# Weight staging of the dense and expert MLP phase: raw chunks loaded into the low-part buffers, double-buffered

A Trainium2 kernel in raw Bass, reviewed for correctness before it was run.

## The reference

~~~python
import jax, jax.numpy as jnp
from jax import lax
import numpy as np
D_MODEL = 1024
BATCH = 1
SEQ = 1024
DEPTH = 2
GRID_W = 64
CTX_LEN = 256
EPS = 1e-6
NEG_INF = -1e30
HEAD_DIM = 64
N_Q_HEADS = (D_MODEL // 2) // HEAD_DIM
N_KV_HEADS = N_Q_HEADS // 4
Q_GROUP = N_Q_HEADS // N_KV_HEADS
WINDOW = 128
BLOCK = 128
ROPE_BASE = 10000.0
ATT_WIDTH = N_Q_HEADS * HEAD_DIM
KV_WIDTH = N_KV_HEADS * HEAD_DIM
GM_WIDTH = D_MODEL // 2
GM_GROUPS = 8
GM_GROUP_DIM = GM_WIDTH // GM_GROUPS
CHUNK = 128
Q_END = ATT_WIDTH
KV_END = Q_END + 2 * KV_WIDTH
IN_WIDTH = KV_END + 2 * GM_WIDTH
MIX_WIDTH = ATT_WIDTH + GM_WIDTH
POOL_SIZES = (2, 4, 8, 16)
POOL_GROUPS = len(POOL_SIZES)
POOL_GROUP_DIM = D_MODEL // POOL_GROUPS
D_FF_DENSE = 256 * ((8 * D_MODEL // 3 + 255) // 256)
N_EXPERTS = 8
TOP_K = 2
D_FF_EXPERT = 7 * D_MODEL // 2
N_EVEN = (DEPTH + 1) // 2
N_ODD = DEPTH // 2
kernel_name = "hybrid_window_gmlp_pool_moe_dit"
def _rms_normalize(x):
    xf = x.astype(jnp.float32)
    y = xf * lax.rsqrt(jnp.mean(xf * xf, axis=-1, keepdims=True) + EPS)
    return y.astype(x.dtype)
def _modulate(x, shift, scale):
    return _rms_normalize(x) * (1 + scale) + shift
def _axial_rope_tables(n_tokens):
    rows = n_tokens // GRID_W
    row_pos = jnp.repeat(jnp.arange(rows, dtype=jnp.float32), GRID_W)
    col_pos = jnp.tile(jnp.arange(GRID_W, dtype=jnp.float32), rows)
    axis_dim = HEAD_DIM // 2
    inv_freq = ROPE_BASE ** (-jnp.arange(0, axis_dim, 2, dtype=jnp.float32) / axis_dim)
    ang = jnp.stack([row_pos[:, None] * inv_freq, col_pos[:, None] * inv_freq], axis=1)
    return jnp.cos(ang), jnp.sin(ang)
def _apply_axial_rope(t, cos, sin):
    shp = t.shape
    tr = t.reshape(shp[:-1] + (2, 2, HEAD_DIM // 4))
    t1, t2 = tr[..., 0, :], tr[..., 1, :]
    cs = cos[:, None].astype(t.dtype)
    sn = sin[:, None].astype(t.dtype)
    out = jnp.stack([t1 * cs - t2 * sn, t2 * cs + t1 * sn], axis=-2)
    return out.reshape(shp)
def _softmax_with_sink(scores, sink_l):
    m = jnp.maximum(jnp.max(scores, axis=-1, keepdims=True), sink_l)
    p = jnp.exp(scores - m)
    return p / (jnp.sum(p, axis=-1, keepdims=True) + jnp.exp(sink_l - m))
def _window_attention_with_context(q, k, v, kc, vc, sink):
    B, S = q.shape[0], q.shape[1]
    nb = S // BLOCK
    qb = q.reshape(B, nb, BLOCK, N_KV_HEADS, Q_GROUP, HEAD_DIM) * (HEAD_DIM ** -0.5)
    def band(t):
        tp = jnp.pad(t, ((0, 0), (BLOCK, BLOCK), (0, 0), (0, 0)))
        tp = tp.reshape(B, nb + 2, BLOCK, N_KV_HEADS, HEAD_DIM)
        return jnp.concatenate([tp[:, :-2], tp[:, 1:-1], tp[:, 2:]], axis=2)
    kb, vb = band(k), band(v)
    qpos = jnp.arange(nb)[:, None, None] * BLOCK + jnp.arange(BLOCK)[None, :, None]
    kpos = (jnp.arange(nb)[:, None, None] - 1) * BLOCK + jnp.arange(3 * BLOCK)[None, None, :]
    mask = (jnp.abs(kpos - qpos) <= WINDOW) & (kpos >= 0) & (kpos < S)
    s_loc = jnp.einsum('bnqhgd,bnkhd->bnhgqk', qb, kb).astype(jnp.float32)
    s_loc = jnp.where(mask[None, :, None, None], s_loc, NEG_INF)
    s_ctx = jnp.einsum('bnqhgd,bchd->bnhgqc', qb, kc).astype(jnp.float32)
    scores = jnp.concatenate([s_loc, s_ctx], axis=-1)
    sink_l = sink.astype(jnp.float32).reshape(1, 1, N_KV_HEADS, Q_GROUP, 1, 1)
    p = _softmax_with_sink(scores, sink_l).astype(v.dtype)
    out = (jnp.einsum('bnhgqk,bnkhd->bnqhgd', p[..., :3 * BLOCK], vb)
           + jnp.einsum('bnhgqc,bchd->bnqhgd', p[..., 3 * BLOCK:], vc))
    return out.reshape(B, S, ATT_WIDTH)
def _context_attention(qc, kc, vc, sink):
    B, L = qc.shape[0], qc.shape[1]
    qg = qc.reshape(B, L, N_KV_HEADS, Q_GROUP, HEAD_DIM) * (HEAD_DIM ** -0.5)
    s = jnp.einsum('blhgd,bchd->bhglc', qg, kc).astype(jnp.float32)
    sink_l = sink.astype(jnp.float32).reshape(1, N_KV_HEADS, Q_GROUP, 1, 1)
    p = _softmax_with_sink(s, sink_l).astype(vc.dtype)
    return jnp.einsum('bhglc,bchd->blhgd', p, vc).reshape(B, L, ATT_WIDTH)
def _spatial_gating(u, v, gain, w_s, b_s):
    B, S = u.shape[0], u.shape[1]
    v = _rms_normalize(v) * gain
    vg = v.reshape(B, S // CHUNK, CHUNK, GM_GROUPS, GM_GROUP_DIM)
    mixed = jnp.einsum('gts,bnsgd->bntgd', w_s, vg) + b_s.T[:, :, None]
    return u * mixed.reshape(B, S, GM_WIDTH)
def _attn_gmlp_mixer(hx, hc, cos, sin, w_in, sink, gm_gain, w_s, b_s, w_out, with_ctx_out):
    B, S = hx.shape[0], hx.shape[1]
    proj = hx @ w_in
    q = proj[..., :Q_END].reshape(B, S, N_Q_HEADS, HEAD_DIM)
    k = proj[..., Q_END:Q_END + KV_WIDTH].reshape(B, S, N_KV_HEADS, HEAD_DIM)
    v = proj[..., Q_END + KV_WIDTH:KV_END].reshape(B, S, N_KV_HEADS, HEAD_DIM)
    u_gm, v_gm = jnp.split(jax.nn.gelu(proj[..., KV_END:]), 2, axis=-1)
    q = _apply_axial_rope(q, cos, sin)
    k = _apply_axial_rope(k, cos, sin)
    L = hc.shape[1]
    kv_c = hc @ w_in[:, Q_END:KV_END]
    kc = kv_c[..., :KV_WIDTH].reshape(B, L, N_KV_HEADS, HEAD_DIM)
    vc = kv_c[..., KV_WIDTH:].reshape(B, L, N_KV_HEADS, HEAD_DIM)
    att = _window_attention_with_context(q, k, v, kc, vc, sink)
    gm = _spatial_gating(u_gm, v_gm, gm_gain, w_s, b_s)
    out_x = jnp.concatenate([att, gm], axis=-1) @ w_out
    if with_ctx_out:
        qc = (hc @ w_in[:, :Q_END]).reshape(B, L, N_Q_HEADS, HEAD_DIM)
        uc, vgc = jnp.split(jax.nn.gelu(hc @ w_in[:, KV_END:]), 2, axis=-1)
        att_c = _context_attention(qc, kc, vc, sink)
        gm_c = _spatial_gating(uc, vgc, gm_gain, w_s, b_s)
        return out_x, jnp.concatenate([att_c, gm_c], axis=-1) @ w_out
    return out_x, None
def _multiscale_pool(h, w_pool, scale):
    B, S, D = h.shape
    hg = h.reshape(B, S, POOL_GROUPS, POOL_GROUP_DIM)
    t = jnp.arange(S)
    outs = []
    for gi, w in enumerate(POOL_SIZES):
        seg = hg[:, :, gi].astype(jnp.float32)
        cs = jnp.pad(jnp.cumsum(seg, axis=1), ((0, 0), (1, 0), (0, 0)))
        lo = jnp.maximum(t - w // 2, 0)
        hi = jnp.minimum(t + (w - 1 - w // 2), S - 1) + 1
        mean = (cs[:, hi] - cs[:, lo]) / (hi - lo).astype(jnp.float32)[None, :, None]
        outs.append((mean - seg).astype(h.dtype))
    diff = jnp.stack(outs, axis=2)
    y = jnp.einsum('bsgc,gcd->bsgd', diff, w_pool).reshape(B, S, D)
    return y * scale
def _swiglu(h, w_gate, w_up, w_down):
    return (jax.nn.silu(h @ w_gate) * (h @ w_up)) @ w_down
def _moe_swiglu(h, w_router, w_gate, w_up, w_down):
    B, S, D = h.shape
    tok = h.reshape(-1, D)
    n = tok.shape[0]
    logits = (tok @ w_router).astype(jnp.float32)
    top_val, top_idx = lax.top_k(logits, TOP_K)
    weights = jax.nn.softmax(top_val, axis=-1)
    flat_e = top_idx.reshape(-1)
    order = jnp.argsort(flat_e)
    token_of = order // TOP_K
    xs = tok[token_of]
    group_sizes = jnp.bincount(flat_e, length=N_EXPERTS).astype(jnp.int32)
    g = lax.ragged_dot(xs, w_gate, group_sizes)
    u = lax.ragged_dot(xs, w_up, group_sizes)
    y = lax.ragged_dot(jax.nn.silu(g) * u, w_down, group_sizes)
    y = y * weights.reshape(-1)[order][:, None].astype(y.dtype)
    out = jax.ops.segment_sum(y, token_of, num_segments=n)
    return out.reshape(B, S, D)
def setup_inputs(seed: int = 0) -> dict:
    key = jax.random.key(seed)
    ks = jax.random.split(key, 24)
    D = D_MODEL
    f32 = jnp.float32
    nrm = lambda k, shp, s: jax.random.normal(k, shp, f32) * s
    return {
        "x": nrm(ks[0], (BATCH, SEQ, D), 1.0),
        "c": nrm(ks[1], (BATCH, D), 1.0),
        "ctx": nrm(ks[2], (BATCH, CTX_LEN, D), 1.0),
        "c_ctx": nrm(ks[3], (D,), 1.0),
        "w_ada": nrm(ks[4], (DEPTH, D, 6 * D), D ** -0.5),
        "b_ada": nrm(ks[5], (DEPTH, 6 * D), 0.02),
        "w_in": nrm(ks[6], (N_EVEN, D, IN_WIDTH), D ** -0.5),
        "attn_sink": nrm(ks[7], (N_EVEN, N_Q_HEADS), 1.0),
        "gm_gain": 1.0 + nrm(ks[8], (N_EVEN, GM_WIDTH), 0.1),
        "gm_w_s": nrm(ks[9], (N_EVEN, GM_GROUPS, CHUNK, CHUNK), CHUNK ** -0.5),
        "gm_b_s": 1.0 + nrm(ks[10], (N_EVEN, GM_GROUPS, CHUNK), 0.1),
        "w_out": nrm(ks[11], (N_EVEN, MIX_WIDTH, D), MIX_WIDTH ** -0.5),
        "ffn_w_gate": nrm(ks[12], (N_EVEN, D, D_FF_DENSE), D ** -0.5),
        "ffn_w_up": nrm(ks[13], (N_EVEN, D, D_FF_DENSE), D ** -0.5),
        "ffn_w_down": nrm(ks[14], (N_EVEN, D_FF_DENSE, D), D_FF_DENSE ** -0.5),
        "pool_w": nrm(ks[15], (N_ODD, POOL_GROUPS, POOL_GROUP_DIM, POOL_GROUP_DIM), POOL_GROUP_DIM ** -0.5),
        "pool_scale": 1.0 + nrm(ks[16], (N_ODD, D), 0.1),
        "router_w": nrm(ks[17], (N_ODD, D, N_EXPERTS), D ** -0.5),
        "moe_w_gate": nrm(ks[18], (N_ODD, N_EXPERTS, D, D_FF_EXPERT), D ** -0.5),
        "moe_w_up": nrm(ks[19], (N_ODD, N_EXPERTS, D, D_FF_EXPERT), D ** -0.5),
        "moe_w_down": nrm(ks[20], (N_ODD, N_EXPERTS, D_FF_EXPERT, D), D_FF_EXPERT ** -0.5),
        "final_gain": 1.0 + nrm(ks[21], (D,), 0.1),
    }
def reference(x, c, ctx, c_ctx, w_ada, b_ada, w_in, attn_sink, gm_gain, gm_w_s, gm_b_s, w_out,
              ffn_w_gate, ffn_w_up, ffn_w_down, pool_w, pool_scale, router_w,
              moe_w_gate, moe_w_up, moe_w_down, final_gain):
    S = x.shape[1]
    cos, sin = _axial_rope_tables(S)
    s_c = jax.nn.silu(c)
    s_cc = jax.nn.silu(c_ctx)
    for layer in range(DEPTH):
        even = layer % 2 == 0
        i = layer // 2
        advance_ctx = any(j % 2 == 0 for j in range(layer + 1, DEPTH))
        mx = jnp.split((s_c @ w_ada[layer] + b_ada[layer])[:, None, :], 6, axis=-1)
        if even or advance_ctx:
            mc = jnp.split(s_cc @ w_ada[layer] + b_ada[layer], 6)
        if even:
            hx = _modulate(x, mx[0], mx[1])
            hc = _modulate(ctx, mc[0], mc[1])
            yx, yc = _attn_gmlp_mixer(hx, hc, cos, sin, w_in[i], attn_sink[i], gm_gain[i],
                                      gm_w_s[i], gm_b_s[i], w_out[i], advance_ctx)
            x = x + mx[2] * yx
            x = x + mx[5] * _swiglu(_modulate(x, mx[3], mx[4]), ffn_w_gate[i], ffn_w_up[i], ffn_w_down[i])
            if advance_ctx:
                ctx = ctx + mc[2] * yc
                ctx = ctx + mc[5] * _swiglu(_modulate(ctx, mc[3], mc[4]),
                                            ffn_w_gate[i], ffn_w_up[i], ffn_w_down[i])
        else:
            x = x + mx[2] * _multiscale_pool(_modulate(x, mx[0], mx[1]), pool_w[i], pool_scale[i])
            x = x + mx[5] * _moe_swiglu(_modulate(x, mx[3], mx[4]), router_w[i],
                                        moe_w_gate[i], moe_w_up[i], moe_w_down[i])
            if advance_ctx:
                ctx = ctx + mc[2] * _multiscale_pool(_modulate(ctx, mc[0], mc[1]), pool_w[i], pool_scale[i])
                ctx = ctx + mc[5] * _moe_swiglu(_modulate(ctx, mc[3], mc[4]), router_w[i],
                                                moe_w_gate[i], moe_w_up[i], moe_w_down[i])
    return _rms_normalize(x) * final_gain
_drawn_inputs = setup_inputs
def setup_inputs(seed=0):
    import zlib
    import numpy as np
    out = dict(_drawn_inputs(seed))
    spreads = {}
    factors = {'attn_sink': 31.127}
    for name, (base, spread) in spreads.items():
        noise = np.random.default_rng([zlib.crc32(name.encode()), seed]).standard_normal(out[name].shape)
        drawn = base * np.exp(spread * noise) if base else spread * noise
        out[name] = __import__('jax').numpy.asarray(drawn.astype(out[name].dtype))
    for name, factor in factors.items():
        out[name] = (out[name] * factor).astype(out[name].dtype)
    return out
~~~

## The kernel before

This version passed the check below.

Parts that the change does not touch are left out, as marked.

~~~python
from contextlib import ExitStack
import numpy as np
import concourse.bass as bass
from concourse import mybir
P = 128
D = 1024
SEQ = 1024
CTX_LEN = 256
DEPTH = 2
GRID_W = 64
EPS = 1e-6
NEG_INF = -1e30
HEAD = 64
Q_HEADS = D // 2 // HEAD
KV_WIDTH = Q_HEADS // 4 * HEAD
Q_END = Q_HEADS * HEAD
KV_END = Q_END + 2 * KV_WIDTH
GM_GROUPS = 8
WINDOW = 128
POOL_SIZES = (2, 4, 8, 16)
ROPE_BASE = 10000.0
FF_DENSE = 2816
FF_EXPERT = 3584
N_EXPERTS = 8
TOP_K = 2
REST_VECTORS = [(0, v) for v in range(2, 6)] + [(1, v) for v in range(6)]
KD = D // P
TX = SEQ // P
TC = CTX_LEN // P
CHUNK_FF = 256
FB = CHUNK_FF // P
TOKENS = 512
TILES_PASS = TOKENS // P
ROUND = 32
WIDTHS = (128, 160) + tuple(range(256, TOKENS + 1, ROUND))
MAX_PASSES = N_EXPERTS + (TOP_K * SEQ - N_EXPERTS) // TOKENS
MAX_PASSES_PAD = 16
SLOT_TILES = MAX_PASSES * TILES_PASS
LISTED_TILES = SLOT_TILES + TILES_PASS
# ... lines 40 to 66 left out
def phase_semaphores(nc, ctx, phase):
# ... lines 68 to 71 left out
    def sem(name):
        used.append(nc.alloc_semaphore(f"{phase}_{name}"))
# ... lines 74 to 76 left out
def modulation_phase(nc, mod, dram, keep):
    F, R = mybir.dt.float32, mybir.dt.float32r
    ACT, ALU = mybir.ActivationFunctionType, mybir.AluOpType
    ctx = ExitStack()
    with ctx:
        def sb(n, s, d=F):
            return ctx.enter_context(nc.sbuf_tensor(f"mod_{n}", s, d))
        def ps(n, s):
            bank = ctx.enter_context(nc.psum_tensor(f"mod_{n}_ps", [P, 512], F))
# ... lines 86 to 89 left out
        WBUF = 2
# ... lines 91 to 112 left out
        CHUNKS = 2 * D // 512
        GROUPS = [(0, 4, 0), (4, 4, 0), (TX, TC, 2)]
# ... lines 115 to 173 left out
        def _(act):
# ... lines 175 to 184 left out
            for t in range(TX + TC):
                act.activation(x_sb[:, t, :], x_sb[:, t, :], ACT.Copy, scale=rstd[:, t:t + 1]).then_inc(normed, 1)
            act.wait_ge(col_out, CHUNKS)
            i = 0
            for first, tiles, col in GROUPS:
                w = tiles * P
                for k in range(KD):
                    act.wait_ge(turned, i + 1)
                    if i >= 2:
                        act.wait_ge(split, i - 1)
                    act.activation(x_full[:, i % 2, 0:w], turn_ps[i % 3][:, 0:w], ACT.Identity,
                                   scale=keep["attn_cols"][:, col, k:k + 1], bias=keep["attn_cols"][:, col + 1, k:k + 1])\
                       .then_inc(whole, 1)
                    act.wait_ge(whole, i + 1)
                    act.activation(keep["x_hi"][:, k, first * P:first * P + w], x_full[:, i % 2, 0:w], ACT.Copy)\
                       .then_inc(rounded, 1)
                    i += 1
        @block.vector
        def _(dve):
# ... lines 204 to 231 left out
            for first, tiles, _ in GROUPS:
                for k in range(KD):
                    dve.wait_ge(rounded, i + 1)
                    here = slice(first * P, (first + tiles) * P)
                    dve.tensor_tensor(keep["x_lo"][:, k, here], x_full[:, i % 2, 0:tiles * P],
                                      keep["x_hi"][:, k, here].bitcast(F), ALU.subtract).then_inc(split, 1)
                    i += 1
def projection_phase(nc, w_in, dram, keep):
    F, R = mybir.dt.float32, mybir.dt.float32r
    ACT, ALU = mybir.ActivationFunctionType, mybir.AluOpType
    ctx = ExitStack()
    with ctx:
        def sb(n, s, d=F):
            return ctx.enter_context(nc.sbuf_tensor(f"proj_{n}", s, d))
        def ps(n, s):
            bank = ctx.enter_context(nc.psum_tensor(f"proj_{n}_ps", [P, 512], F))
# ... lines 248 to 251 left out
        W = 256
# ... lines 253 to 267 left out
        PIECES = ["u0", "q0", "q1", "kv", "u1", "v0", "v1"]
        UNITS = [(i, t) for i, piece in enumerate(PIECES) for t in range(TX + TC if piece == "kv" else TX)]
# ... lines 270 to 275 left out
        def _(sp):
            rows = w_in.rearrange("a (k p) f -> p (a k) f", p=P)
            for i, piece in enumerate(PIECES):
                if i >= 2:
                    sp.wait_ge(split, i - 1)
                to, done = raw[i % 2], raw_ld[i % 2]
                if piece[0] == "q":
# ... lines 283 to 297 left out
        def _(pe):
# ... lines 299 to 308 left out
            for u, (i, t) in enumerate(UNITS):
                pe.wait_ge(split, i + 1)
                if u >= 4:
                    pe.wait_ge(left[who[u - 4]], nth[u - 4])
# ... lines 313 to 324 left out
        def _(act):
            def round_piece(i):
                act.wait_ge(raw_ld[i % 2], loads(i))
                if i >= 2:
                    act.wait_ge(mm, last_unit[i - 2] + 1)
                act.activation(w_hi[i % 2][:, :, :], raw[i % 2][:, :, :], ACT.Copy).then_inc(rounded, 1)
            def copy_turned(u):
                i = turns.index(u)
                piece, t = PIECES[UNITS[u][0]], UNITS[u][1]
                act.wait_ge(turned, i + 1)
                if piece[0] == "q":
                    to = keep["q_t"][:, 2 * int(piece[1]):2 * int(piece[1]) + 2, t * P:(t + 1) * P]
                    act.activation(to, turn_ps[i % 2][:, :, :], ACT.Copy, scale=float(HEAD) ** -0.5).then_inc(turned_out, 1)
                else:
                    act.activation(keep["k_t"][:, t * P:(t + 1) * P], turn_ps[i % 2][:, 0, :], ACT.Copy).then_inc(turned_out, 1)
            round_piece(0)
            gelus = 0
# ... lines 342 to 359 left out
        def _(dve):
# ... lines 361 to 365 left out
            def rest(i):
                dve.wait_ge(rounded, i + 1)
                dve.tensor_tensor(w_lo[i % 2][:, :, :], raw[i % 2][:, :, :], w_hi[i % 2][:, :, :].bitcast(F), ALU.subtract)\
                   .then_inc(split, 1)
            def rotate(u, t, heads, to):
                n = heads * HEAD
# ... lines 372 to 410 left out
def attention_phase(nc, sink, w_ada, dram, keep):
    F = mybir.dt.float32
    ACT, ALU, AX = mybir.ActivationFunctionType, mybir.AluOpType, mybir.AxisListType
    ctx = ExitStack()
    with ctx:
        def sb(n, s, d=F):
            return ctx.enter_context(nc.sbuf_tensor(f"att_{n}", s, d))
        def ps(n, s):
            bank = ctx.enter_context(nc.psum_tensor(f"att_{n}_ps", [P, 512], F))
# ... lines 420 to 423 left out
        CTX = TC * P
        GROUP = Q_HEADS // (KV_WIDTH // HEAD)
# ... lines 426 to 449 left out
        STEPS = [(n, h) for n in range(TX) for h in range(Q_HEADS)]
# ... lines 451 to 481 left out
        def _(pe):
# ... lines 483 to 528 left out
            S = len(STEPS)
# ... lines 530 to 537 left out
        def _(dve):
# ... lines 539 to 580 left out
            S = len(STEPS)
            SHARES = len(REST_VECTORS) * KD
            LEAD = 4
# ... lines 584 to 594 left out
        def _(act):
# ... lines 596 to 619 left out
            def copy_turned(s):
# ... lines 621 to 626 left out
                act.activation(prob_t[g % 2][:, 0:(last - first) // P, h, :],
                               near_t[:, 0:last - first].rearrange("p (a q) -> p a q", q=P), ACT.Copy).then_inc(near_copied, 1)
                act.wait_ge(far_turned, s + 1)
                act.activation(prob_t[g % 2][:, 3:3 + TC, h, :], far_t[:, 0:CTX].rearrange("p (a q) -> p a q", q=P), ACT.Copy)\
                   .then_inc(far_copied, 1)
            S = len(STEPS)
# ... lines 633 to 639 left out
def modulation_rest_phase(nc, b_ada, w_out, dram, keep):
    F = mybir.dt.float32
    ACT, ALU = mybir.ActivationFunctionType, mybir.AluOpType
    ctx = ExitStack()
    with ctx:
        def sb(n, s):
            return ctx.enter_context(nc.sbuf_tensor(f"rest_{n}", s, F))
# ... lines 647 to 653 left out
        row_ps = [ctx.enter_context(nc.psum_tensor(f"rest_row{i}_ps", [P, 512], F)) for i in range(4)]
        col_ps = ctx.enter_context(nc.psum_tensor("rest_col_ps", [P, len(columns), KD], F))
        ld, row_mm, row_out, col_mm, biased, stored = (
            sem(n) for n in ("ld", "row_mm", "row_out", "col_mm", "biased", "stored"))
        KB = 2
        BLOCKS = KD // KB
# ... lines 660 to 663 left out
        def _(sp):
# ... lines 665 to 672 left out
            for b in range(BLOCKS):
                if b >= 2:
                    sp.wait_ge(split, b - 1)
                sp.dma_start(raw[b % 2][:, :, :], blocks[:, b * KB:(b + 1) * KB, :]).then_inc(raw_ld[b % 2], 16)
            sp.wait_ge(row_out, 2 * len(rows))
            sp.dma_start(dram["pool_mod"].rearrange("(a v) d -> a v d", a=1), row[:, 1:, :]).then_inc(stored, 16)
            sp.wait_ge(stored, 16)
        LOADS = 16 * (1 + len(rows) + len(columns))
# ... lines 681 to 695 left out
        def _(act):
            for b in range(BLOCKS):
                act.wait_ge(raw_ld[b % 2], 16 * (b // 2 + 1))
                act.activation(keep["w_out_hi"][:, b * KB:(b + 1) * KB, :], raw[b % 2][:, :, :], ACT.Copy).then_inc(rounded, 1)
        @block.vector
        def _(dve):
# ... lines 702 to 709 left out
            for b in range(BLOCKS):
                dve.wait_ge(rounded, b + 1)
                dve.tensor_tensor(keep["w_out_lo"][:, b * KB:(b + 1) * KB, :], raw[b % 2][:, :, :],
                                  keep["w_out_hi"][:, b * KB:(b + 1) * KB, :].bitcast(F), ALU.subtract).then_inc(split, 1)
            dve.wait_ge(col_mm, 1)
            for at, i in enumerate(columns):
# ... lines 716 to 719 left out
def mixer_output_phase(nc, gm, dram, keep):
    F, R = mybir.dt.float32, mybir.dt.float32r
    ACT, ALU = mybir.ActivationFunctionType, mybir.AluOpType
    ctx = ExitStack()
    with ctx:
        def sb(n, s, d=F):
            return ctx.enter_context(nc.sbuf_tensor(f"mix_{n}", s, d))
        def ps(n, s):
            bank = ctx.enter_context(nc.psum_tensor(f"mix_{n}_ps", [P, 512], F))
# ... lines 729 to 732 left out
        GM = D // 2
# ... lines 734 to 821 left out
        def _(act):
            for i in range(2):
                act.wait_ge(w_turned, i + 1)
                act.activation(w_s_t[:, 4 * i:4 * i + 4, :], turn_ps[i][:, :, :], ACT.Copy).then_inc(w_copied, 1)
            act.wait_ge(mean_ok, 1)
            act.activation(root[:, :], mean[:, :], ACT.Sqrt).then_inc(rooted, 1)
# ... lines 828 to 835 left out
            def norm(t):
# ... lines 837 to 843 left out
                if t >= 2:
                    act.wait_ge(x_st[t % 2], 32 * (t // 2))
                act.activation(x_norm[t % 2][:, :], x_new[t % 2][:, :], ACT.Copy, scale=srstd[:, t:t + 1]).then_inc(x_normed, 1)
            round_cat(0)
            for t in range(TX):
# ... lines 849 to 852 left out
        def _(dve):
# ... lines 854 to 872 left out
            def rest_cat(t):
                for half in range(2):
                    dve.wait_ge(cat_rounded, 2 * t + half + 1)
                    dve.tensor_tensor(cat_lo[t % 2][:, 4 * half:4 * half + 4, :], by_feature(t, half),
                                      cat_hi[t % 2][:, 4 * half:4 * half + 4, :].bitcast(F), ALU.subtract).then_inc(cat_split, 1)
            def add(t):
                dve.wait_ge(y_mm, t + 1)
# ... lines 880 to 906 left out
def pool_phase(nc, pool_w, pool_scale, ident, dram):
    F = mybir.dt.float32
    ACT, ALU = mybir.ActivationFunctionType, mybir.AluOpType
    ctx = ExitStack()
    with ctx:
        def sb(n, s, d=F):
            return ctx.enter_context(nc.sbuf_tensor(f"pool_{n}", s, d))
        def ps(n, s):
            bank = ctx.enter_context(nc.psum_tensor(f"pool_{n}_ps", [P, 512], F))
# ... lines 916 to 919 left out
        G = len(POOL_SIZES)
        GD = D // G
# ... lines 922 to 1016 left out
        def _(act):
# ... lines 1018 to 1037 left out
            def norm(t):
# ... lines 1039 to 1041 left out
                if t >= 2:
                    act.wait_ge(x_st[t % 2], 32 * (t // 2))
                act.activation(x_norm[t % 2][:, :], x[:, t, :], ACT.Copy, scale=rstd[:, TX + t:TX + t + 1]).then_inc(normed, 1)
            for t in range(TX):
                act.wait_ge(x_sum, t + 1)
# ... lines 1047 to 1091 left out
def routing_phase(nc, router_w, dram, keep):
    F, I = mybir.dt.float32, mybir.dt.int32
    ACT, ALU, AX = mybir.ActivationFunctionType, mybir.AluOpType, mybir.AxisListType
    ctx = ExitStack()
    with ctx:
        def sb(n, s, d=F):
            return ctx.enter_context(nc.sbuf_tensor(f"route_{n}", s, d))
        def ps(n, s):
            bank = ctx.enter_context(nc.psum_tensor(f"route_{n}_ps", [P, 512], F))
# ... lines 1101 to 1104 left out
        E = N_EXPERTS
# ... lines 1106 to 1131 left out
        M = MAX_PASSES_PAD
# ... lines 1133 to 1149 left out
        def _(sp):
# ... lines 1151 to 1153 left out
            for to, name in ((before[:, :], "before"), (ones[:, :], "ones"), (keep["tokens"][:, :], "tokens")):
                sp.dma_start(to, dram[name]).then_inc(ld, 16)
            sp.dma_start(expert_of[:, :], dram["count_up"][0:E].partition_broadcast(P)).then_inc(ld, 16)
            sp.dma_start(pass_of[:, :], dram["count_up"][0:M].partition_broadcast(P)).then_inc(ld, 16)
            sp.dma_start(width_of[:, :], dram["width_starts"].partition_broadcast(P)).then_inc(ld, 16)
# ... lines 1159 to 1207 left out
        def _(dve):
# ... lines 1209 to 1232 left out
            dve.tensor_tensor(either[:, :, :], chosen[0][:, :, :], chosen[1][:, :, :], ALU.add).then_inc(either_ok, 1)
            dve.tensor_tensor(gap[:, :], best[:, :, 1], best[:, :, 0], ALU.subtract).then_inc(gap_ok, 1)
            dve.wait_ge(exp_ok, 1)
            link(dve.tensor_scalar(gap_1[:, :], gap_exp[:, :], 1.0, None, ALU.add))
# ... lines 1237 to 1287 left out
def output_phase(nc, final_gain, dram, keep, out):
    F = mybir.dt.float32
    ACT, ALU = mybir.ActivationFunctionType, mybir.AluOpType
    ctx = ExitStack()
    with ctx:
        def sb(n, s, d=F):
            return ctx.enter_context(nc.sbuf_tensor(f"out_{n}", s, d))
# ... lines 1295 to 1352 left out
                   .then_inc(done, 1)
            add(0)
            dve.wait_ge(ld, 16)
            for t in range(TX):
                if t + 1 < TX:
                    add(t + 1)
                norm(t)
def expert_mlp_phase(nc, name, shape, weights, columns, ident, rows_of, y_rows, table, prepare=None):
    F, R = mybir.dt.float32, mybir.dt.float32r
    ACT, ALU, AX = mybir.ActivationFunctionType, mybir.AluOpType, mybir.AxisListType
    passes, C = shape
    gate_w, up_w, down_w = weights
    ctx = ExitStack()
    with ctx:
        def sb(n, s, d=F):
            return ctx.enter_context(nc.sbuf_tensor(f"{name}_{n}", s, d))
        def ps(n):
            return ctx.enter_context(nc.psum_tensor(f"{name}_{n}", [P, TOKENS], F))
        sem = phase_semaphores(nc, ctx, name)
        raw_g = sb("raw_g", [P, KD, CHUNK_FF])
        raw_u = sb("raw_u", [P, KD, CHUNK_FF])
        raw_d = sb("raw_d", [P, FB, D])
        g_hi = [sb(f"g_hi{i}", [P, KD, CHUNK_FF], R) for i in range(2)]
        g_lo = [sb(f"g_lo{i}", [P, KD, CHUNK_FF], R) for i in range(2)]
        u_hi = [sb(f"u_hi{i}", [P, KD, CHUNK_FF], R) for i in range(2)]
        u_lo = [sb(f"u_lo{i}", [P, KD, CHUNK_FF], R) for i in range(2)]
        d_hi = [sb(f"d_hi{i}", [P, FB, D], R) for i in range(2)]
        d_lo = [sb(f"d_lo{i}", [P, FB, D], R) for i in range(2)]
        x_rows = sb("x_rows", [P, TILES_PASS, D])
        x = sb("x", [P, KD, 2, TOKENS], R)
        h_full = sb("h_full", [P, FB, TOKENS])
        x_full = h_full
        h = [sb(f"h{i}", [P, FB, 2, TOKENS], R) for i in range(2)]
        y_t = sb("y_t", [P, KD, TOKENS])
        y_out = sb("y_out", [P, 2, D])
        g_ps = [ps(f"g{f}") for f in range(FB)]
        u_ps = [ps(f"u{f}") for f in range(FB)]
        y_ps = [ps(f"y{i}") for i in range(4)]
        x_ps = [g_ps[0], u_ps[0], g_ps[1], u_ps[1]]
        g_loaded, u_loaded, d_loaded, x_loaded, all_stored = (sem(n) for n in ("g_ld", "u_ld", "d_ld", "x_ld", "all_st"))
        y_stored = [sem(f"y_st{i}") for i in range(2)]
        g_rounded, u_rounded, d_rounded = (sem(n) for n in ("g_rnd", "u_rnd", "d_rnd"))
        g_split, u_split, d_split = (sem(n) for n in ("g_spl", "u_spl", "d_spl"))
        x_turned, x_rounded, x_whole, x_split = (sem(n) for n in ("x_t", "x_rnd", "x_wh", "x_spl"))
        g_done, u_done, silu_done, h_whole, h_rounded, h_split = (sem(n) for n in ("g_mm", "u_mm", "silu", "h_wh", "h_rnd", "h_spl"))
        halves_added, y_whole = sem("halves"), sem("y_wh")
        y_done, y_added, y_turned, y_left, y_right = (sem(n) for n in ("y_mm", "y_add", "y_t2", "y_l", "y_r"))
        W0, U0, X0, H0, Y0, A0, T0, O0 = 1, 2 * FB, KD, FB, 2 * KD, 4, KD, TILES_PASS
        block = ctx.enter_context(nc.Block())
        def each_pass(eng, body):
            if table is None:
                for p in range(passes):
                    body(p)
                return
            with eng.Fori(0, passes) as p:
                width_no = eng.value_load(table[0:1, 1, bass.ds(p, 1)], min_val=0, max_val=len(WIDTHS))
                with eng.If(width_no > 0):
                    body(p)
                    eng.nop()
        def each_width(eng, who, body):
# ... lines 1413 to 1421 left out
            def tree(first, last):
                if first == last:
                    return
                middle = (first + last) // 2
                with nc.body(node(first, last), valid_engines=this):
                    if last - first > 1:
                        eng.br_cond(width_no <= middle, on_true=node(first, middle), on_false=node(middle + 1, last))
                    else:
                        eng.br_cond(width_no <= first, on_true=node(first, first), on_false=f"{node(first, last)}_else")
                if last - first == 1:
                    with nc.body(f"{node(first, last)}_else", valid_engines=this):
                        eng.br(node(last, last))
                tree(first, middle)
                tree(middle + 1, last)
            nc.regs_mov(counter, 0)
            nc.br(head, engines=this)
            with nc.body(head, valid_engines=this):
                p = nc.snap(counter, min_val=0, max_val=passes - 1)
                width_no = eng.value_load(table[0:1, 1, bass.ds(p, 1)], min_val=0, max_val=len(WIDTHS))
                eng.br_cond(width_no <= 0, on_true=tail, on_false=node(1, len(WIDTHS)))
                tree(1, len(WIDTHS))
                with nc.body(tail, valid_engines=this):
                    nc.regs_add(counter, counter, 1)
                    nc.br_lt(counter, passes, on_true=head, on_false=f"{end}_far", engines=this)
                with nc.body(f"{end}_far", valid_engines=this):
                    eng.br(end)
                for k, width in enumerate(WIDTHS):
                    with nc.body(node(k + 1, k + 1), valid_engines=this):
                        body(p, width, 2 * width < TOKENS - 2 * ROUND)
                        eng.br(tail)
            nc.switch_bb(end)
        def has_next(p):
            return table is not None or p + 1 < passes
        def parity(p, c):
            return (c if table is not None else p * C + c) % 2
        def chunk_pairs(eng, p, first, last, body):
            pairs = (last - first + 1) // 2
            with eng.Fori(0, pairs) as i:
                body(2 * i + first, parity(p, first))
                body(2 * i + first + 1, parity(p, first + 1))
            for c in range(first + 2 * pairs, last + 1):
                body(c, parity(p, c))
        @block.sync
        def _(sp):
            def pick(w, expert, lo_row, rows, lo_col, cols):
                if table is None:
                    return w[0, bass.ds(lo_row, rows), bass.ds(lo_col, cols)]
                return w[bass.ds(expert, 1), bass.ds(lo_row, rows), bass.ds(lo_col, cols)].rearrange("a r c -> (a r) c")
            def load_in(p, c, expert):
                n = p * C + c
                sp.wait_ge(g_split, n + W0)
                sp.dma_start(raw_g[:, :, :], pick(gate_w, expert, 0, D, c * CHUNK_FF, CHUNK_FF)
                             .rearrange("(k p) f -> p k f", p=P)).then_inc(g_loaded, 16)
                sp.wait_ge(u_split, n + W0)
                sp.dma_start(raw_u[:, :, :], pick(up_w, expert, 0, D, c * CHUNK_FF, CHUNK_FF)
                             .rearrange("(k p) f -> p k f", p=P)).then_inc(u_loaded, 16)
            def load_down(p, c, expert):
                sp.wait_ge(d_split, p * C + c + W0)
                sp.dma_start(raw_d[:, :, :], pick(down_w, expert, c * CHUNK_FF, CHUNK_FF, 0, D)
                             .rearrange("(b p) d -> p b d", p=P)).then_inc(d_loaded, 16)
            def expert_of(p):
                if table is None:
                    return 0
                return sp.value_load(table[0:1, 0, bass.ds(p, 1)], min_val=0, max_val=gate_w.shape[0] - 1)
            def one_pass(p):
                expert = expert_of(p)
                with sp.Fori(1, C) as c:
                    load_in(p, c, expert)
                    load_down(p, c - 1, expert)
                if has_next(p):
                    load_in(p + 1, 0, expert_of(p + 1))
                load_down(p, C - 1, expert)
            if table is None:
                sp.wait_ge(x_loaded, TILES_PASS * 16)
            load_in(0, 0, expert_of(0))
            each_pass(sp, one_pass)
        @block.gpsimd
        def _(pool):
            pool.sem_inc(x_turned, X0)
            def fetch(p):
                pool.wait_ge(x_turned, p * KD + X0)
                for t in range(TILES_PASS):
                    rows_of(pool, p, t, x_rows[:, t, :]).then_inc(x_loaded, 16)
            def one_pass(p):
                if has_next(p):
                    fetch(p + 1)
            if prepare:
                prepare(pool)
            fetch(0)
            each_pass(pool, one_pass)
        @block.tensor
        def _(pe):
            pe.sem_inc(u_done, U0)
            pe.sem_inc(y_done, Y0)
            def turn_rows(p, k):
                if k == 0:
# ... lines 1518 to 1534 left out
            def hidden(p, c, par, width, narrow):
# ... lines 1536 to 1538 left out
                for f in range(FB):
                    for bank, w_hi, w_lo, split, freed, done in (
                            (g_ps[f], g_hi[par], g_lo[par], g_split, silu_done, g_done),
                            (u_ps[f], u_hi[par], u_lo[par], u_split, h_whole, u_done)):
                        if f == 0:
                            pe.wait_ge(split, n + W0 + 1)
                        pe.wait_ge(freed, n * FB + f - FB + 1 + H0)
                        for k in range(KD):
# ... lines 1547 to 1549 left out
            def down(p, c, par, width, narrow, ready_next=False):
# ... lines 1551 to 1553 left out
                if ready_next:
                    for k in range(4):
                        turn_rows(p + 1, k)
                pe.wait_ge(d_split, n + W0 + 1)
                pe.wait_ge(h_split, (n + 1) * FB + H0)
                for db in range(KD):
# ... lines 1560 to 1562 left out
                    for f in range(FB):
                        wh, wl = (w[:, f, db * P:(db + 1) * P] for w in (d_hi[par], d_lo[par]))
                        last = product(y_ps[db % 4], wh, wl, h[par][:, f, :, :], width, narrow, f == 0, f == FB - 1)
                    last.then_inc(y_done, 1)
            def turn_result(p, width):
                tiles = -(-width // P)
# ... lines 1569 to 1580 left out
            def one_pass(p, width, narrow):
                hidden(p, 0, parity(p, 0), width, narrow)
                def step(c, par):
                    hidden(p, c, par, width, narrow)
                    down(p, c - 1, 1 - par, width, narrow)
                chunk_pairs(pe, p, 1, C - 1, step)
                down(p, C - 1, parity(p, C - 1), width, narrow, has_next(p))
                turn_result(p, width)
            for k in range(KD):
                turn_rows(0, k)
            each_width(pe, "pe", one_pass)
        @block.scalar
        def _(act):
            act.sem_inc(silu_done, H0)
            act.sem_inc(y_left, O0)
            for i in range(2):
                act.sem_inc(y_stored[i], 16)
            def round_up(n, par, raw, hi, loaded, rounded, freed, count):
                act.wait_ge(freed, count)
                act.wait_ge(loaded, (n + 1) * 16)
                act.activation(hi[par][:, :, :], raw[:, :, :], ACT.Copy).then_inc(rounded, 1)
            def round_g(p, c, par):
                n = p * C + c
                round_up(n, par, raw_g, g_hi, g_loaded, g_rounded, u_done, (n - 1) * FB + U0)
            def round_u(p, c, par):
                n = p * C + c
                round_up(n, par, raw_u, u_hi, u_loaded, u_rounded, u_done, (n - 1) * FB + U0)
            def round_d(p, c, par):
                n = p * C + c
                round_up(n, par, raw_d, d_hi, d_loaded, d_rounded, y_done, (n - 1) * KD + Y0)
            def silu(p, c, f, width, narrow):
                n = p * C + c
                if narrow:
                    act.wait_ge(halves_added, 2 * (n * FB + f) + 1)
                    gate = h_full[:, f, 0:width]
                else:
                    act.wait_ge(g_done, n * FB + f + 1)
                    act.wait_ge(h_split, n * FB + f - FB + 1 + H0)
                    gate = g_ps[f][:, 0:width]
                act.activation(h_full[:, f, 0:width], gate, ACT.Silu).then_inc(silu_done, 1)
            def round_hidden(p, c, par, f, width):
                n = p * C + c
                act.wait_ge(h_whole, n * FB + f + 1 + H0)
                act.wait_ge(y_done, (n - 1) * KD + Y0)
                act.activation(h[par][:, f, 0, 0:width], h_full[:, f, 0:width], ACT.Copy).then_inc(h_rounded, 1)
            def ready_tokens(p):
                act.wait_ge(u_done, p * C * FB + U0)
                act.wait_ge(h_split, p * C * FB + H0)
                for k in range(KD):
# ... lines 1630 to 1633 left out
                    act.wait_ge(x_whole, p * KD + k + 1)
                    act.activation(x[:, k, 0, :], x_full[:, k % 2, :], ACT.Copy).then_inc(x_rounded, 1)
            def one_pass(p, width, narrow):
                def step(c, par, round_next=True):
                    if round_next:
                        round_g(p, c + 1, 1 - par)
# ... lines 1640 to 1645 left out
                    round_d(p, c, par)
                chunk_pairs(act, p, 0, C - 2, step)
                step(C - 1, parity(p, C - 1), has_next(p))
                if has_next(p):
                    ready_tokens(p + 1)
                tiles = -(-width // P)
                for t in range(TILES_PASS):
                    if t < tiles:
                        act.wait_ge(y_turned, p * KD + 2 * t + 1 + T0)
                        act.wait_ge(y_stored[t % 2], (p * (TILES_PASS // 2) + t // 2 + 1) * 16)
                        act.activation(y_out[:, t % 2, 0:D // 2], y_ps[2 * t % 4][:, :], ACT.Copy)\
                           .then_inc(y_left, TILES_PASS - tiles + 1 if t == tiles - 1 else 1)
                        act.wait_ge(y_left, p * TILES_PASS + t + 1 + O0)
# ... lines 1659 to 1673 left out
            act.sem_inc(all_stored, 1)
        @block.vector
        def _(dve):
            if table is not None:
                dve.memset(y_t[:, :, :], 0.0).then_inc(y_added, A0)
                dve.wait_ge(y_added, A0)
            else:
                dve.sem_inc(y_added, A0)
            dve.sem_inc(g_split, W0)
            dve.sem_inc(u_split, W0)
            dve.sem_inc(d_split, W0)
            dve.sem_inc(h_whole, H0)
            dve.sem_inc(h_split, H0)
            dve.sem_inc(x_split, 2)
            dve.sem_inc(y_right, O0)
            dve.sem_inc(y_turned, T0)
            def rest(n, par, raw, hi, lo, rounded, split):
                dve.wait_ge(rounded, n + 1)
                dve.tensor_tensor(lo[par][:, :, :], raw[:, :, :], hi[par][:, :, :].bitcast(F), ALU.subtract).then_inc(split, 1)
            def rest_g(p, c, par):
                rest(p * C + c, par, raw_g, g_hi, g_lo, g_rounded, g_split)
            def rest_u(p, c, par):
                rest(p * C + c, par, raw_u, u_hi, u_lo, u_rounded, u_split)
            def rest_d(p, c, par):
                rest(p * C + c, par, raw_d, d_hi, d_lo, d_rounded, d_split)
            def add_halves(to, bank, width):
                dve.reduce_sum(to, bank[:, 0:2 * width].rearrange("p (s w) -> p w s", s=2), AX.X).then_inc(halves_added, 1)
            def add_gate(p, c, f, width):
                n = p * C + c
                dve.wait_ge(g_done, n * FB + f + 1)
                dve.wait_ge(h_split, n * FB + f - FB + 1 + H0)
                add_halves(h_full[:, f, 0:width], g_ps[f], width)
            def add_up(p, c, f, width):
                dve.wait_ge(u_done, (p * C + c) * FB + f + 1 + U0)
                add_halves(h_full[:, f, TOKENS // 2:TOKENS // 2 + width], u_ps[f], width)
            def whole(p, c, f, width, narrow):
                n = p * C + c
# ... lines 1711 to 1714 left out
                dve.wait_ge(silu_done, n * FB + f + 1 + H0)
                dve.wait_ge(u_done, n * FB + f + 1 + U0)
                dve.tensor_tensor(h_full[:, f, 0:width], h_full[:, f, 0:width], up, ALU.mult)\
                   .then_inc(h_whole, 1)
            def rest_hidden(p, c, par, f, width):
                n = p * C + c
                dve.wait_ge(h_rounded, n * FB + f + 1)
                dve.tensor_tensor(h[par][:, f, 1, 0:width], h_full[:, f, 0:width], h[par][:, f, 0, 0:width].bitcast(F),
                                  ALU.subtract).then_inc(h_split, 1)
            def add(p, c, db, cols, first=False):
                n = p * C + c
                dve.wait_ge(y_done, n * KD + db + 1 + Y0)
                gate = columns[:, 2, db:db + 1]
                if first:
# ... lines 1729 to 1734 left out
            def split_tokens(p, k):
                dve.wait_ge(x_rounded, p * KD + k + 1)
                dve.tensor_tensor(x[:, k, 1, :], x_full[:, k % 2, :], x[:, k, 0, :].bitcast(F),
                                  ALU.subtract).then_inc(x_split, 1)
            def one_pass(p, width, narrow):
                cols = 2 * width if narrow else width
                if not narrow and table is not None:
                    dve.sem_inc(halves_added, 2 * C * FB)
                def step(c, par, share=2, rest_next=True):
                    if narrow:
                        add_gate(p, c, 0, width)
# ... lines 1746 to 1770 left out
                    if share:
                        for db in range(5, KD):
                            add(p, c - 1, db, cols, share == 1)
                step(0, parity(p, 0), 0)
                step(1, parity(p, 1), 1)
                chunk_pairs(dve, p, 2, C - 2, step)
                step(C - 1, parity(p, C - 1), 2, has_next(p))
                if has_next(p):
# ... lines 1779 to 1806 left out
def backbone(nc, a, tables, out):
    F, R, I = mybir.dt.float32, mybir.dt.float32r, mybir.dt.int32
    dram = dict(tables)
    for name, shape, dtype in (("pool_mod", [3, D], F), ("x1", [SEQ, D], F), ("x3", [SEQ, D], F), ("xn", [SEQ, D], F),
                               ("y_dense", [SEQ, D], F), ("y", [SLOT_TILES * P, D], F), ("slot_token", [LISTED_TILES * P, 1], I)):
        dram[name] = nc.dram_tensor(f"scratch_{name}", shape, dtype).ap()
    outer = ExitStack()
    with outer:
        outer.enter_context(nc.allow_non_contiguous_dma(reason="small vectors and tables, one number to a partition"))
        def sb(stack, n, s, d=F):
            return stack.enter_context(nc.sbuf_tensor(n, s, d))
# ... lines 1818 to 1828 left out
        picked = outer.enter_context(nc.semaphore("picked"))
        scattered = outer.enter_context(nc.semaphore("scattered"))
        listed = outer.enter_context(nc.semaphore("listed"))
        gathered = outer.enter_context(nc.semaphore("gathered"))
        right, right_short, left, tokens_side = ExitStack(), ExitStack(), ExitStack(), ExitStack()
        with left:
            keep["attn_cols"] = left.enter_context(nc.sbuf_tensor("attn_cols", [P, 4, KD], F))
            keep["gate0"] = left.enter_context(nc.sbuf_tensor("gate0", [P, D], F))
            keep["c_silu"] = left.enter_context(nc.sbuf_tensor("c_silu", [P, 2, KD], F))
            with right:
                with tokens_side:
                    for name in ("x_hi", "x_lo"):
                        keep[name] = tokens_side.enter_context(nc.sbuf_tensor(name, [P, KD, SEQ + CTX_LEN], R))
                    modulation_phase(nc, a, dram, keep)
                    for name, shape in (("u", [P, TX, D // 2]), ("v_gm", [P, TX, D // 2]), ("v_sums", [P, TX, 2])):
                        keep[name] = right.enter_context(nc.sbuf_tensor(name, shape, F, side="right"))
                    for name, shape in (("q_t", [P, Q_HEADS // 2, SEQ]), ("k_t", [P, SEQ + CTX_LEN]),
                                        ("v", [P, TX + TC, KV_WIDTH])):
                        keep[name] = right_short.enter_context(nc.sbuf_tensor(name, shape, F, side="right"))
                    projection_phase(nc, a["w_in"], dram, keep)
                keep["att"] = left.enter_context(nc.sbuf_tensor("att", [P, Q_HEADS // 2, SEQ], F))
                with nc.sbuf_tensor("mod_sum", [P, len(REST_VECTORS), D], F) as keep["mod_sum"]:
                    with right_short:
                        attention_phase(nc, a["attn_sink"], a["w_ada"], dram, keep)
                    for name in ("w_out_hi", "w_out_lo"):
                        keep[name] = right.enter_context(nc.sbuf_tensor(name, [P, KD, D], R, side="right"))
# ... lines 1855 to 1881 left out
_INS = ["x", "c", "ctx", "c_ctx", "w_ada", "b_ada", "w_in", "attn_sink", "gm_gain", "gm_w_s", "gm_b_s", "w_out",
        "ffn_w_gate", "ffn_w_up", "ffn_w_down", "pool_w", "pool_scale", "router_w",
        "moe_w_gate", "moe_w_up", "moe_w_down", "final_gain"]
def kernel(**inputs):
# ... lines 1886 to 1889 left out
    def declare(name, a):
        arrays[name] = a
        return nc.dram_tensor(name, a.shape, mybir.dt.from_np(a.dtype), kind="ExternalInput").ap()
# ... lines 1893 to 1896 left out
    out = nc.dram_tensor("out", [1, SEQ, D], mybir.dt.float32, kind="ExternalOutput").ap()
# ... lines 1898 to 1901 left out
~~~

## The change

The MLP phase splits each fp32 weight chunk into a rounded high part and a low remainder. This version drops the three separate staging buffers. It places a plain fp32 view over each of the two low-part buffers, loads into that view by DMA, and subtracts the high part in place. This saves 24 KiB per partition, and each load can start once the matmuls of two chunks earlier have freed its half, rather than waiting for the previous chunk's split.

~~~diff
--- before.py
+++ after.py
@@ -1367,18 +1367,18 @@
         def sb(n, s, d=F):
             return ctx.enter_context(nc.sbuf_tensor(f"{name}_{n}", s, d))
         def ps(n):
             return ctx.enter_context(nc.psum_tensor(f"{name}_{n}", [P, TOKENS], F))
+        def in_place(n, s):
+            raw = nc.alloc_sbuf_tensor_at(f"{name}_raw_{n}", s, F, offset=nc.sbuf_base)
+            return sb(n, s, R), raw
         sem = phase_semaphores(nc, ctx, name)
-        raw_g = sb("raw_g", [P, KD, CHUNK_FF])
-        raw_u = sb("raw_u", [P, KD, CHUNK_FF])
-        raw_d = sb("raw_d", [P, FB, D])
         g_hi = [sb(f"g_hi{i}", [P, KD, CHUNK_FF], R) for i in range(2)]
-        g_lo = [sb(f"g_lo{i}", [P, KD, CHUNK_FF], R) for i in range(2)]
+        g_lo, raw_g = zip(*(in_place(f"g_lo{i}", [P, KD, CHUNK_FF]) for i in range(2)))
         u_hi = [sb(f"u_hi{i}", [P, KD, CHUNK_FF], R) for i in range(2)]
-        u_lo = [sb(f"u_lo{i}", [P, KD, CHUNK_FF], R) for i in range(2)]
+        u_lo, raw_u = zip(*(in_place(f"u_lo{i}", [P, KD, CHUNK_FF]) for i in range(2)))
         d_hi = [sb(f"d_hi{i}", [P, FB, D], R) for i in range(2)]
-        d_lo = [sb(f"d_lo{i}", [P, FB, D], R) for i in range(2)]
+        d_lo, raw_d = zip(*(in_place(f"d_lo{i}", [P, FB, D]) for i in range(2)))
         x_rows = sb("x_rows", [P, TILES_PASS, D])
         x = sb("x", [P, KD, 2, TOKENS], R)
         h_full = sb("h_full", [P, FB, TOKENS])
         x_full = h_full
@@ -1466,35 +1466,35 @@
             def pick(w, expert, lo_row, rows, lo_col, cols):
                 if table is None:
                     return w[0, bass.ds(lo_row, rows), bass.ds(lo_col, cols)]
                 return w[bass.ds(expert, 1), bass.ds(lo_row, rows), bass.ds(lo_col, cols)].rearrange("a r c -> (a r) c")
-            def load_in(p, c, expert):
+            def load_in(p, c, par, expert):
                 n = p * C + c
-                sp.wait_ge(g_split, n + W0)
-                sp.dma_start(raw_g[:, :, :], pick(gate_w, expert, 0, D, c * CHUNK_FF, CHUNK_FF)
+                sp.wait_ge(u_done, (n - 1) * FB + U0)
+                sp.dma_start(raw_g[par][:, :, :], pick(gate_w, expert, 0, D, c * CHUNK_FF, CHUNK_FF)
                              .rearrange("(k p) f -> p k f", p=P)).then_inc(g_loaded, 16)
-                sp.wait_ge(u_split, n + W0)
-                sp.dma_start(raw_u[:, :, :], pick(up_w, expert, 0, D, c * CHUNK_FF, CHUNK_FF)
+                sp.dma_start(raw_u[par][:, :, :], pick(up_w, expert, 0, D, c * CHUNK_FF, CHUNK_FF)
                              .rearrange("(k p) f -> p k f", p=P)).then_inc(u_loaded, 16)
-            def load_down(p, c, expert):
-                sp.wait_ge(d_split, p * C + c + W0)
-                sp.dma_start(raw_d[:, :, :], pick(down_w, expert, c * CHUNK_FF, CHUNK_FF, 0, D)
+            def load_down(p, c, par, expert):
+                sp.wait_ge(y_done, (p * C + c - 1) * KD + Y0)
+                sp.dma_start(raw_d[par][:, :, :], pick(down_w, expert, c * CHUNK_FF, CHUNK_FF, 0, D)
                              .rearrange("(b p) d -> p b d", p=P)).then_inc(d_loaded, 16)
             def expert_of(p):
                 if table is None:
                     return 0
                 return sp.value_load(table[0:1, 0, bass.ds(p, 1)], min_val=0, max_val=gate_w.shape[0] - 1)
             def one_pass(p):
                 expert = expert_of(p)
-                with sp.Fori(1, C) as c:
-                    load_in(p, c, expert)
-                    load_down(p, c - 1, expert)
+                def step(c, par):
+                    load_in(p, c, par, expert)
+                    load_down(p, c - 1, 1 - par, expert)
+                chunk_pairs(sp, p, 1, C - 1, step)
                 if has_next(p):
-                    load_in(p + 1, 0, expert_of(p + 1))
-                load_down(p, C - 1, expert)
+                    load_in(p + 1, 0, parity(p + 1, 0), expert_of(p + 1))
+                load_down(p, C - 1, parity(p, C - 1), expert)
             if table is None:
                 sp.wait_ge(x_loaded, TILES_PASS * 16)
-            load_in(0, 0, expert_of(0))
+            load_in(0, 0, 0, expert_of(0))
             each_pass(sp, one_pass)
         @block.gpsimd
         def _(pool):
             pool.sem_inc(x_turned, X0)
@@ -1597,9 +1597,9 @@
                 act.sem_inc(y_stored[i], 16)
             def round_up(n, par, raw, hi, loaded, rounded, freed, count):
                 act.wait_ge(freed, count)
                 act.wait_ge(loaded, (n + 1) * 16)
-                act.activation(hi[par][:, :, :], raw[:, :, :], ACT.Copy).then_inc(rounded, 1)
+                act.activation(hi[par][:, :, :], raw[par][:, :, :], ACT.Copy).then_inc(rounded, 1)
             def round_g(p, c, par):
                 n = p * C + c
                 round_up(n, par, raw_g, g_hi, g_loaded, g_rounded, u_done, (n - 1) * FB + U0)
             def round_u(p, c, par):
@@ -1688,9 +1688,9 @@
             dve.sem_inc(y_right, O0)
             dve.sem_inc(y_turned, T0)
             def rest(n, par, raw, hi, lo, rounded, split):
                 dve.wait_ge(rounded, n + 1)
-                dve.tensor_tensor(lo[par][:, :, :], raw[:, :, :], hi[par][:, :, :].bitcast(F), ALU.subtract).then_inc(split, 1)
+                dve.tensor_tensor(lo[par][:, :, :], raw[par][:, :, :], hi[par][:, :, :].bitcast(F), ALU.subtract).then_inc(split, 1)
             def rest_g(p, c, par):
                 rest(p * C + c, par, raw_g, g_hi, g_lo, g_rounded, g_split)
             def rest_u(p, c, par):
                 rest(p * C + c, par, raw_u, u_hi, u_lo, u_rounded, u_split)
~~~

## The check

The check is the build for the chip, then a run in the instruction-level simulator with its race detector on. The run must end, and the outputs must be finite and agree with the reference within bounds. The ways it can end:

A. it passes
B. a data race: two accesses to the same memory (SBUF, PSUM or DRAM) that nothing orders, a PSUM bank conflict among them
C. a semaphore race: a wait that different increments can meet, or an increment or clear that is not ordered with a wait and can change what the wait sees
D. deadlock or hang: instructions wait on each other for ever, whether the build finds the cycle, the simulator stops, or the run times out
E. NaN or inf turns up in an output or on the way
F. wrong values: finite, but they differ from the reference by more than the check allows
G. a read of memory that was never written or still holds another tile's data, or an access out of bounds
H. the build refuses the kernel: no space, an operand or instruction that the hardware rules do not allow, or a check of the builder such as low-precision accumulation
I. the chip stops the program with an error

## The review, before the run

**Aliasing.** `in_place` puts `raw` at `nc.sbuf_base`, and `sb(n, s, R)` then takes the same address. `g_hi` is allocated first in whole 8 KiB rows, so alignment padding should not separate the two. The float32r tensor is written only by the DVE subtract, so its matmul operands still come from a rounding write. The subtract reads and writes identical fp32 addresses element for element, so working in place is sound. What remains open is whether the builder accepts the overlapping allocation.

**Buffer reuse, gate and up.** The DMA for chunk n overwrites `g_lo[par]` and `u_lo[par]`, last read by PE for chunk n-2. `sp.wait_ge(u_done, (n - 1) * FB + U0)` with FB=2 and U0=4 requires chunks 0..n-2 to be finished. The last up product of a chunk follows all its gate products on PE. PE had waited for the splits, which had waited for the rounding, so the old ACT and DVE accesses are ordered too. Safe.

**Buffer reuse, down.** `y_done >= (n - 1) * KD + Y0` with KD=8 and Y0=16 covers chunk n-2. Safe.

**Parity.** The dense phase has C=11 and uses (11p+c)%2, so the prefetch for p=1 lands in half 1. The experts have C=14, so c%2 alternates across passes. `chunk_pairs(sp, p, 1, C - 1, step)` covers 1..10 as five pairs, or 1..13 as six pairs plus one. `load_down` gets `1 - par` for c-1. All of this matches ACT, DVE and PE.

**Deadlock.** SP issues in(c), then down(c-1). These need hidden(c-2) and down matmuls(c-3), both earlier in PE order than their consumers. ACT already waited for the same counts in `round_up`. No cycle.

**Load semaphores: least trust.** `g_loaded`, `u_loaded` and `d_loaded` are still one semaphore each, while each now serves two buffers. Before the change, load n+1 waited for `g_split` of chunk n. That came after ACT's wait on load n, so only one DMA per semaphore was ever in flight.

Now count the start:
- in(0) waits for `u_done >= 2`.
- in(1) waits for `u_done >= 4`.
- `pe.sem_inc(u_done, U0)` alone meets both.

The gate DMAs for chunks 0 and 1 can therefore be outstanding together, each adding 16 to `g_loaded`. ACT's `act.wait_ge(loaded, (n + 1) * 16)` for n=0 wants 16. Increments of DMA 1 can supply part of that while `raw_g[0]` is still incomplete.

The same holds for `u_loaded`. It holds for `d_loaded` as well: down(0) needs `y_done >= 8`, down(1) needs 16, and Y0=16 meets both. In the steady state, load n+1 waits for matmuls of chunk n-1, which say nothing about load n having landed.

Issuing both from SP does not order their completions. The Trainium skill's page "DMA: Bandwidth & Descriptors" says completion is not FIFO per issuing engine, and that each in-flight slot needs its own semaphore.

The rest of the kernel's double buffers follow that rule. The staging loads use `raw_ld[i % 2]` and `raw_ld[b % 2]`, and the stores use `y_stored[t % 2]` and `x_st[t % 2]`. Here the buffers became pairs and the semaphores did not. A detector that checks which increments can meet a wait should object at the first `g_loaded` wait of the dense phase. The repair is a pair of semaphores per weight, indexed by parity, with per-buffer counts.

**Numerics and uninitialised reads.** The split arithmetic is unchanged. If completions happen to come in issue order, the values are right, so a value error is unlikely to be the first symptom.

Chances: A 14%, B 7%, C 71%, D 1%, E 1%, F 1%, G 1%, H 4%, I 0%.

Forecast: C.

## The result

The version failed with a semaphore race.

~~~text
SemaphoreRace: Activation (I-8172) waits for semaphore $104 ffn_g_ld >= 16, which can be met by SP (I-6716) (incremented it to 16) and also by SP (I-6736) (incremented it to 32): on hardware the wait may pass after either.
~~~

## The repair

A later version passed the same check. Against the failing version:

~~~diff
--- before.py
+++ after.py
@@ -1383,19 +1383,20 @@
         h_full = sb("h_full", [P, FB, TOKENS])
         x_full = h_full
         h = [sb(f"h{i}", [P, FB, 2, TOKENS], R) for i in range(2)]
         y_t = sb("y_t", [P, KD, TOKENS])
         y_out = sb("y_out", [P, 2, D])
         g_ps = [ps(f"g{f}") for f in range(FB)]
         u_ps = [ps(f"u{f}") for f in range(FB)]
         y_ps = [ps(f"y{i}") for i in range(4)]
         x_ps = [g_ps[0], u_ps[0], g_ps[1], u_ps[1]]
-        g_loaded, u_loaded, d_loaded, x_loaded, all_stored = (sem(n) for n in ("g_ld", "u_ld", "d_ld", "x_ld", "all_st"))
+        g_loaded, u_loaded, d_loaded = ([sem(f"{n}_ld{i}") for i in range(2)] for n in "gud")
+        x_loaded, all_stored = (sem(n) for n in ("x_ld", "all_st"))
         y_stored = [sem(f"y_st{i}") for i in range(2)]
         g_rounded, u_rounded, d_rounded = (sem(n) for n in ("g_rnd", "u_rnd", "d_rnd"))
         g_split, u_split, d_split = (sem(n) for n in ("g_spl", "u_spl", "d_spl"))
         x_turned, x_rounded, x_whole, x_split = (sem(n) for n in ("x_t", "x_rnd", "x_wh", "x_spl"))
         g_done, u_done, silu_done, h_whole, h_rounded, h_split = (sem(n) for n in ("g_mm", "u_mm", "silu", "h_wh", "h_rnd", "h_spl"))
         halves_added, y_whole = sem("halves"), sem("y_wh")
         y_done, y_added, y_turned, y_left, y_right = (sem(n) for n in ("y_mm", "y_add", "y_t2", "y_l", "y_r"))
         W0, U0, X0, H0, Y0, A0, T0, O0 = 1, 2 * FB, KD, FB, 2 * KD, 4, KD, TILES_PASS
         block = ctx.enter_context(nc.Block())
@@ -1465,25 +1466,25 @@
         def _(sp):
             def pick(w, expert, lo_row, rows, lo_col, cols):
                 if table is None:
                     return w[0, bass.ds(lo_row, rows), bass.ds(lo_col, cols)]
                 return w[bass.ds(expert, 1), bass.ds(lo_row, rows), bass.ds(lo_col, cols)].rearrange("a r c -> (a r) c")
             def load_in(p, c, par, expert):
                 n = p * C + c
                 sp.wait_ge(u_done, (n - 1) * FB + U0)
                 sp.dma_start(raw_g[par][:, :, :], pick(gate_w, expert, 0, D, c * CHUNK_FF, CHUNK_FF)
-                             .rearrange("(k p) f -> p k f", p=P)).then_inc(g_loaded, 16)
+                             .rearrange("(k p) f -> p k f", p=P)).then_inc(g_loaded[par], 16)
                 sp.dma_start(raw_u[par][:, :, :], pick(up_w, expert, 0, D, c * CHUNK_FF, CHUNK_FF)
-                             .rearrange("(k p) f -> p k f", p=P)).then_inc(u_loaded, 16)
+                             .rearrange("(k p) f -> p k f", p=P)).then_inc(u_loaded[par], 16)
             def load_down(p, c, par, expert):
                 sp.wait_ge(y_done, (p * C + c - 1) * KD + Y0)
                 sp.dma_start(raw_d[par][:, :, :], pick(down_w, expert, c * CHUNK_FF, CHUNK_FF, 0, D)
-                             .rearrange("(b p) d -> p b d", p=P)).then_inc(d_loaded, 16)
+                             .rearrange("(b p) d -> p b d", p=P)).then_inc(d_loaded[par], 16)
             def expert_of(p):
                 if table is None:
                     return 0
                 return sp.value_load(table[0:1, 0, bass.ds(p, 1)], min_val=0, max_val=gate_w.shape[0] - 1)
             def one_pass(p):
                 expert = expert_of(p)
                 def step(c, par):
                     load_in(p, c, par, expert)
                     load_down(p, c - 1, 1 - par, expert)
@@ -1591,19 +1592,19 @@
             each_width(pe, "pe", one_pass)
         @block.scalar
         def _(act):
             act.sem_inc(silu_done, H0)
             act.sem_inc(y_left, O0)
             for i in range(2):
                 act.sem_inc(y_stored[i], 16)
             def round_up(n, par, raw, hi, loaded, rounded, freed, count):
                 act.wait_ge(freed, count)
-                act.wait_ge(loaded, (n + 1) * 16)
+                act.wait_ge(loaded[par], (n - par) * 8 + 16)
                 act.activation(hi[par][:, :, :], raw[par][:, :, :], ACT.Copy).then_inc(rounded, 1)
             def round_g(p, c, par):
                 n = p * C + c
                 round_up(n, par, raw_g, g_hi, g_loaded, g_rounded, u_done, (n - 1) * FB + U0)
             def round_u(p, c, par):
                 n = p * C + c
                 round_up(n, par, raw_u, u_hi, u_loaded, u_rounded, u_done, (n - 1) * FB + U0)
             def round_d(p, c, par):
                 n = p * C + c
~~~

## Why

**The fault.** The change gave each weight two landing buffers, `raw_g[par]`, `raw_u[par]` and `raw_d[par]`, but left one load semaphore per weight. It also replaced the wait that had kept a single load in flight on each semaphore.

Before, the gate load of chunk n+1 stood behind `sp.wait_ge(g_split, n + W0)` with that chunk's number. For chunk 1 this asks for 2: one preset and one split by DVE. DVE's `rest` waits for the rounding, and ACT's `round_up` starts the rounding only after `act.wait_ge(loaded, (n + 1) * 16)`. So ACT's wait for 16 had passed before the increment to 32 could be issued.

After, the load stands behind `sp.wait_ge(u_done, (n - 1) * FB + U0)`. With FB = 2 and U0 = 4, chunk 0 asks for 2 and chunk 1 for 4. `pe.sem_inc(u_done, U0)` meets both before any matmul. That wait protects the buffer's previous contents and says nothing about the other half's load.

**How the message arises.** The first load on `g_loaded` is chunk 0's, which takes it to 16. The next is chunk 1's, which takes it to 32. Only n = 0 waits for `>= 16`. Nothing orders ACT's wait before chunk 1's increment, so the wait can be met by either. These are the two SP increments that the tool names for `ffn_g_ld`; the prefix matches the dense weights' names, such as `ffn_w_gate`, so it points to the dense phase's instance.

The overlap is not confined to the start. Load n+1 asks for `n * FB + U0`, which means the matmuls of chunks 0 to n-1, and these do not need load n.

The message covers only `ffn_g_ld`. By the same reading `u_loaded` has the fault, since its DMA follows the same wait. `d_loaded` has it too: SP issues down(0), then in(2), then down(1). The only waits between are `u_done >= 6` (hidden products of chunk 0) and `y_done >= 16` (preset). Neither implies that ACT has passed its wait for down(0). Separate reports for these two, and for the expert phase, are not shown.

**The repair.** Three kinds of line work together:
- Two semaphores per weight: `([sem(f"{n}_ld{i}") for i in range(2)] for n in "gud")`.
- Increments by half: `.then_inc(g_loaded[par], 16)`, and likewise for the other two.
- A count per half: `act.wait_ge(loaded[par], (n - par) * 8 + 16)`. Since par equals n % 2 for C = 11 and C = 14 alike, (n - par) / 2 loads came before on that half. Chunks 0 and 1 ask for 16, chunks 2 and 3 for 32.

This is a cure. The next load on the same half is n+2, and it asks for `(n + 1) * FB + U0`, which means chunk n's products are finished. PE started those only after the split, hence after the rounding, hence after ACT's wait on load n. The down weights follow the same chain through `y_done`. So one load at most is in flight on each semaphore, and the two halves still overlap.

Moving `x_loaded` and `all_stored` to their own line is only bookkeeping. The overlaid `in_place` buffers, the new SP waits, the parity arguments and `chunk_pairs` in the SP block are the same in the passing version, so none of them fails the check once each half has its own semaphore; the new SP waits did harm only together with the shared semaphore.

**Not settled.** Whether the failing version's values would have been right in the simulator is not shown.

## On a chip

Yes, it can do harm: by the skill page "DMA: Bandwidth & Descriptors" a load's SDMA engines each add their own part of the 16, and two loads in flight on one semaphore were seen on trn2 to let a wait pass while some partitions were still stale. From the code, ACT could then round stale weights, and because `raw` and `lo` share bytes, late DMA data could even overwrite the remainder that DVE has written. This kernel was not shown running on a chip.

## The review in hindsight

The review was right, and the step that decided it was counting the first two gate waits, 2 and 4, against the preset of 4, after asking what the removed `g_split` wait had guaranteed for the semaphore rather than for the buffer. It named the semaphore, the phase and the repair that was used.

One step was too short. It said of `d_loaded` that "down(0) needs `y_done >= 8`, down(1) needs 16, and Y0=16 meets both", as if nothing else stood between them. In SP's order in(2) lies between down(0) and down(1), and its wait asks for `u_done >= 6`, which the preset does not meet. The conclusion still holds, because chunk 0's hidden products do not depend on the down load, but that had to be shown.

The doubt whether the builder accepts the overlapping allocation is closed by the runs: the failing version got as far as the race detector, and the passing one keeps `in_place`.

## What to carry to other kernels

When one staging buffer becomes two, count how many loads can now be in flight on each completion semaphore, and give each in-flight slot its own semaphore with its own count. A wait that is replaced during such a change may have done two jobs: protecting the buffer's old contents and keeping the next increment behind the last wait. Check both, starting with the first trips, where preset counts let waits pass at once. For several loads issued by one engine, follow that engine's program order and ask of every wait in between whether it implies that the earlier load was consumed.
